# A change to a kernel

A Trainium2 kernel in Tile. Each change is traced through the code before it is run; then its result is given, and at the end why.

## The inputs

From the reference program:

~~~python
D_MODEL = 1024
BATCH = 1
SEQ = 512
DEPTH = 1
CHUNK = 64
Q_BLOCK = 128
ROPE_THETA = 500000.0
EPS = 1e-6
NEG = -1e30
MLA_HEADS = 8
MLA_Q_LORA = 384
MLA_KV_LORA = 256
MLA_NOPE = 64
MLA_ROPE = 32
MLA_V = 64
DSA_HEADS = 8
DSA_HEAD_DIM = 64
DSA_ROT = DSA_HEAD_DIM // 4
IDX_HEADS = 8
IDX_DIM = 64
IDX_ROT = IDX_DIM // 4
DSA_TOPK_MAX = 256
N_GROUPS = 8
EXPERTS_PER_GROUP = 4
N_EXPERTS = N_GROUPS * EXPERTS_PER_GROUP
EXPERT_FF = 256
TOPK_IN_GROUP = 2
IN_SIZES = (
    MLA_Q_LORA,
    MLA_KV_LORA,
    MLA_ROPE,
    DSA_HEADS * DSA_HEAD_DIM,
    DSA_HEADS * DSA_HEAD_DIM,
    DSA_HEADS * DSA_HEAD_DIM,
    IDX_HEADS * IDX_DIM,
    IDX_DIM,
    IDX_HEADS,
    D_MODEL,
    D_MODEL,
)
IN_WIDTH = sum(IN_SIZES)
N_META = 16
CONV_WIDTH = D_MODEL
CONV_KERNEL = 31
RWKV_HEAD = 64
RWKV_HEADS = D_MODEL // RWKV_HEAD
RWKV_WIDTH = RWKV_HEADS * RWKV_HEAD
DECAY_LORA = 64
ICLR_LORA = 64
GATE_LORA = 160
D_FF = 2816
FFN_KERNEL = 3
ALPHA = (2.0 * DEPTH) ** 0.25
def setup_inputs(seed=0):
    out = dict(first_inputs(seed))
    for name, value in second_inputs(seed + 1).items():
        if name != "x":
            out[name + "_2"] = value
    return out
def setup_inputs(seed=0):
    import zlib
    import numpy as np
    out = dict(_drawn_inputs(seed))
    spreads = {}
    factors = {'mla_q_norm_g': 2.944, 'b_router_group': 2.857, 'b_router_expert': 3.609}
    for name, (base, spread) in spreads.items():
        noise = np.random.default_rng([zlib.crc32(name.encode()), seed]).standard_normal(out[name].shape)
        drawn = base * np.exp(spread * noise) if base else spread * noise
        out[name] = __import__('jax').numpy.asarray(drawn.astype(out[name].dtype))
    for name, factor in factors.items():
        out[name] = (out[name] * factor).astype(out[name].dtype)
    return out
~~~

## The kernel

This version passes the check below. Parts that the changes do not touch are left out, as marked.

~~~python
import math
from contextlib import ExitStack
import numpy as np
import concourse.bass as bass
import concourse.tile as tile
from concourse import mybir
from concourse.bass import ds
from concourse._compat import with_exitstack
F32 = mybir.dt.float32
F32R = mybir.dt.float32r
I32 = mybir.dt.int32
AF = mybir.ActivationFunctionType
OP = mybir.AluOpType
# ... lines 14 to 79 left out
def tile_blocks(ctx: ExitStack, tc: tile.TileContext, a, out, dbg=None):
    nc = tc.nc
    V, A, G, TE, SY = nc.vector, nc.scalar, nc.gpsimd, nc.tensor, nc.sync
    X = mybir.AxisListType.X
# ... lines 84 to 86 left out
    sm = front.enter_context(tc.tile_pool(name="small", bufs=1))
    block1 = ExitStack()
    ua, ut, u1 = (block1.enter_context(tc.tile_pool(name=n_, bufs=1, reuse_waits="tile"))
# ... lines 90 to 97 left out
    def U(tag, name, dt=F32, n=512):
        if tag == "H":
            return up.tile([128, 532], dt, name=name, tag=tag, bufs=NU[tag])
        p = {"T": ut, "M": ua, "D": ua, "O": ua, "P": ua}.get(tag, u1)
        return p.tile([128, 512], dt, name=name, tag=tag, bufs=NU[tag])[:, :n]
    def ps(tag, name="ps", n=512):
        return (pm if tag in ("mm", "cb") else pb if tag in ("xg", "ms") else pp).tile([128, 512], F32, name=name, tag=tag, bufs=PS[tag])[:, :n]
# ... lines 105 to 116 left out
    def C(name, rows=128):
        g, o, w = _COFF[name]
        return csts[g][:rows, o:o + w]
    load_consts(0)
    ident = C("ident")
# ... lines 122 to 134 left out
        V.tensor_tensor(l, r, h, op=OP.subtract)
# ... lines 136 to 143 left out
    def wtile1(src, kt, n):
        hs, ls = [], []
# ... lines 146 to 159 left out
        TE.matmul(o, lh, rh, start=start, stop=False)
        TE.matmul(o, lh, rl, start=False, stop=False)
        TE.matmul(o, ll, rh, start=False, stop=stop)
    def rsqrt(x, n, mul, eps):
        p = x.shape[0]
        s = sm.tile([128, 18], F32, name="rsA", bufs=2)[:p, :n]
        y = sm.tile([128, 18], F32, name="rsY", bufs=4)[:p, :n]
        t = sm.tile([128, 18], F32, name="rsT", bufs=2)[:p, :n]
        V.tensor_scalar(s, x, mul, eps, op0=OP.mult, op1=OP.add)
        V.tensor_scalar(y.bitcast(I32), s.bitcast(I32), -0.5, float(0x5f3759df), op0=OP.mult, op1=OP.add)
        for i in range(3):
            V.tensor_tensor(t, y, y, op=OP.mult)
            V.scalar_tensor_tensor(t, t, -0.5, s, op0=OP.mult, op1=OP.mult)
            V.scalar_tensor_tensor(y, t, 1.5, y, op0=OP.add, op1=OP.mult)
        return y
# ... lines 175 to 177 left out
        A.activation(y, x, AF.Sqrt, scale=mul, bias=epst[eps][:p])
# ... lines 179 to 204 left out
    (gmix, gq, gkv, gff), _ = vectors("vec1", [[(a["norm_mix_g"][0], 8), (a["mla_q_norm_g"][0], 3),
                                               (a["mla_kv_norm_g"][0], 2), (a["norm_ffn_g"][0], 8)]])
# ... lines 207 to 221 left out
            p = ps("pt")
# ... lines 223 to 249 left out
        V.tensor_tensor(t[0], x1, co, op=OP.mult)
        V.tensor_tensor(t[1], x_2, si, op=OP.mult)
        V.tensor_tensor(t[2], x_2, co, op=OP.mult)
        V.tensor_tensor(t[3], x1, si, op=OP.mult)
# ... lines 254 to 265 left out
        def body(bp, p, i=i):
# ... lines 267 to 287 left out
    for bp in range(2):
# ... lines 289 to 292 left out
        k2 = U("T", "ki2", n=256).rearrange("p (b s j) -> p b s j", b=2, s=2)
# ... lines 294 to 296 left out
        for s in range(2):
            b = 2 * bp + s
            TE.transpose(p[:, b * 128:(b + 1) * 128], k2[:, s].rearrange("p s j -> p (s j)"), ident)
    evac(kiT, p)
    for bp in range(2):
        for s in range(2):
            b = 2 * bp + s
            for ci, c0, c1, r_ in ((0, 0, 256, rq), (1, 0, 128, rq), (1, 128, 256, rk), (2, 24, 152, rk)):
                v_ = CN[ci, bp][:, s, c0:c1]
                V.tensor_scalar(v_, v_, r_[:, b:b + 1], None, op0=OP.mult)
    cq, ck = [], []
    for lst, gv, f, ci, c0 in ((cq, gq, 0, 0, 0), (cq, gq, 1, 0, 128), (cq, gq, 2, 1, 0),
                               (ck, gkv, 0, 1, 128), (ck, gkv, 1, 2, 24)):
        p = ps("tp")
        for b in range(4):
            TE.transpose(p[:, b * 128:(b + 1) * 128], CN[ci, b // 2][:, b % 2, c0:c0 + 128], ident)
        h_, l_ = U("C", "ch", F32R), U("C", "cl", F32R)
        split_t(h_, l_, p, gv[:, f:f + 1])
        lst.append((h_, l_))
    def heads_fm(c0, tag, name):
        wh, wl = load_w(w_in, c0, 256)
        tms = []
        def body(bp, p):
            d = U("T", "tm").rearrange("p (s c) -> p s c", s=2)
# ... lines 321 to 323 left out
            tms.append(d)
        proj_tm(wh, wl, body)
        res = []
        for f in range(2):
            q = ps("tp")
            for b in range(4):
                TE.transpose(q[:, b * 128:(b + 1) * 128], tms[b // 2][:, b % 2, f * 128:(f + 1) * 128], ident)
            t = U(tag, name)
            evac(t, q)
            res.append(t)
# ... lines 334 to 336 left out
    for bi in (1, 2, 3):
        nk = 128 * (bi + 1)
        sc, wk = (ua.tile([128, nk], F32, name=f"{n_}{bi}") for n_ in ("sc", "wk"))
        for h in range(8):
            if h % 2 == 0:
                pq = [ps("sps", n=nk) for _ in range(2)]
# ... lines 343 to 355 left out
        with tc.high_priority(offset=-PTK):
            for r in range(16):
                m8 = sm.tile([128, 8], F32, name="m8", bufs=2)
                V.max(m8, sc if r == 0 else wk)
                V.match_replace(wk, m8, sc if r == 0 else wk, LOW)
            V.tensor_tensor(wk, wk, sc, op=OP.is_equal)
            V.tensor_scalar(wk, wk, NEG, None, op0=OP.mult)
        sel[bi] = wk
    sel[0] = C("zmask")[:, 384:]
    def attention(bi, qf, kf, v, mask, scale, o_sb):
        nk = 128 * (bi + 1)
        po = ps("po")
        for f in range(2):
            ptbs, ss = [], [ps("sps", n=nk) for _ in range(2)]
# ... lines 370 to 372 left out
            for j in (2 * f, 2 * f + 1):
                s = ss[j % 2]
                st = sm.tile([128, 4], F32, name="st", bufs=5)
# ... lines 376 to 380 left out
                pt = ps("pt", n=nk)
                for kb in range(bi + 1):
                    TE.transpose(pt[:, kb * 128:(kb + 1) * 128], pr[:, kb * 128:(kb + 1) * 128], ident)
                ptb = U("B", "ptb", n=nk)
                evac(ptb, pt)
                ptbs.append(ptb)
# ... lines 387 to 393 left out
    wrt = u1.tile([128, 8, 40], F32, name="wrt")
    SY.dma_start(wrt[:, :, 0:8], kview(a["w_router_group"][0]))
    SY.dma_start(wrt[:, :, 8:40], kview(a["w_router_expert"][0]))
    brt = sm.tile([128, 40], F32, name="brt")
    for c0, nn, src in ((0, 8, a["b_router_group"][0]), (8, 32, a["b_router_expert"][0])):
        SY.dma_start(brt[:, c0:c0 + nn], bass.AP(tensor=src.tensor, offset=src.offset, ap=[[0, 128], [1, nn]]))
    cdr = a["conv_dw_2"][0].rearrange("j c -> (j c)")
    (ln_g, ln_b, mus, w0h, a0h, k_k, k_a, r_k, lxg, lxb, cdb, clg, clb, bgh, l1g, l1b, _, _), vec2 = vectors("vec2", [
# ... lines 402 to 409 left out
        V.tensor_scalar(v_, v_, 0.5, None, op0=OP.mult)
    mu1, k_ah, k_a1 = (cp.tile([128, n_], F32, name=f"vec3{i}") for i, n_ in enumerate((27, 8, 8)))
    V.tensor_scalar(mu1, mus, -1.0, 1.0, op0=OP.mult, op1=OP.add)
    V.tensor_scalar(k_ah, k_a, 0.5, None, op0=OP.mult)
# ... lines 414 to 416 left out
    zm = C("zmask")
    w_uq, w_uk, w_uv = a["w_uq"][0], a["w_uk"][0], a["w_uv"][0]
    def mla_proj(i):
        wh, wl = load_w(w_uq, 384 * i, 384, kt=3)
        qT, kT, va, tq = [], [], [], []
        for b in range(4):
            p = ps("mm", n=384)
# ... lines 424 to 426 left out
            t = U("T", "tq", n=384)
# ... lines 428 to 431 left out
            tq.append(t)
        for h in range(4):
            p = ps("tp")
            for b in range(4):
                TE.transpose(p[:96, b * 128:(b + 1) * 128], tq[b][:, h * 96:(h + 1) * 96], ident)
            t = U("M", "qaT")
            evac(t[:96], p[:96])
            qT.append(t)
        cs = slice(256 * i, 256 * i + 256)
        def src(k0, k1, dst):
            SY.dma_start(dst[:, :2], kview(w_uk)[:, :, cs])
            SY.dma_start(dst[:, 2:], kview(w_uv)[:, :, cs])
        wh, wl = wtile1(src, 4, 256)
        tk = []
        for bp in range(2):
            pk, pv = ps("mm"), ps("mm")
# ... lines 448 to 454 left out
            for s in range(2):
                b = 2 * bp + s
                t = U("T", "tk", n=384)
# ... lines 458 to 460 left out
                tk.append(t)
            t = U("M", "va")
            evac(t, pv)
            va.append(t)
        for h in range(4):
            p = ps("tp")
            for b in range(4):
                TE.transpose(p[:96, b * 128:(b + 1) * 128], tk[b][:, h * 96:(h + 1) * 96], ident)
            t = U("M", "kaT")
            evac(t[:96], p[:96])
            kT.append(t)
        return qT, kT, va
    def split_o(ts, tag):
        res = []
        for t in ts:
            h_, l_ = U(tag, "osh", F32R), U(tag, "osl", F32R)
            halve(t, h_, l_)
            res.append((h_, l_))
        return res
    def mla_attn(qkv):
        qT, kT, va = qkv
        o_sb = [U("O", "oa") for _ in range(2)]
        with tc.high_priority(offset=PAT):
# ... lines 484 to 487 left out
            return split_o(o_sb, "C")
    def dsa_proj(i):
# ... lines 490 to 493 left out
        def body(bp, p):
            t = U("D", "vb")
            evac(t.rearrange("p (s c) -> p s c", s=2), p)
            vb.append(t)
        proj_tm(wh, wl, body)
        return qT, kT, vb
    def dsa_attn(qkv):
        qT, kT, vb = qkv
        o_sb = [U("O", "ob") for _ in range(2)]
        with tc.high_priority(offset=PAT):
# ... lines 504 to 509 left out
    def gates(off, c, tag):
        wh, wl = load_w(w_in, off + 256 * c, 256)
        res = []
        for m in range(2):
            ms = slice(m * 128, (m + 1) * 128)
            pg = ps("mm")
            for k in range(8):
                mm3(pg, wh[k][:, ms], wl[k][:, ms], HH[k], HL[k], k == 0, k == 7)
            t = U(tag, "sg")
            A.activation(t, pg, AF.Sigmoid)
            res.append(t)
        return res
    def oproj(w, c2, osp, body):
        wh, wl = load_w(w, 512 * c2, 512, kt=4)
        for m in range(4):
            ms = slice(m * 128, (m + 1) * 128)
            py = ps("mm")
            for k in range(4):
                mm3(py, wh[k][:, ms], wl[k][:, ms], osp[k][0], osp[k][1], k == 0, k == 3)
# ... lines 529 to 540 left out
        V.tensor_tensor(YA[f], py, YA[f], op=OP.mult)
# ... lines 542 to 545 left out
    for c2 in range(2):
        gb = gates(3816, 2 * c2, "T") + gates(3816, 2 * c2 + 1, "T")
        def body(f, py):
# ... lines 549 to 551 left out
            h_, l_ = U("C", "yh", F32R), U("E", "yl", F32R)
            split_t(h_, l_, t)
            Y.append((h_, l_))
        oproj(a["w_o_b"][0], c2, osb, body)
    x2 = {}
    for b in range(4):
        for s in range(2):
            x2[b, s] = U("H", "x2")
            SY.dma_start(x2[b, s][:, :512], x[b * 128:(b + 1) * 128, s * 512:(s + 1) * 512])
    RS, PLG = [], []
    XD = tc.dram_tile([T1, D], F32, name="rows")
    s8 = sm.tile([128, 8], F32, name="ssf")
    s4 = sm.tile([128, 4], F32, name="ssfs")
    def logits(bp, c):
        if c == 0:
            PLG.append(ps(("tp", "po")[bp]))
        plg = PLG[bp]
        p = ps("pt")
        for b in range(2):
            xb = x2[2 * bp + b, c // 2][:, (c % 2) * 256:(c % 2 + 1) * 256]
            for f in range(2):
                TE.transpose(p[:, (2 * b + f) * 128:(2 * b + f + 1) * 128], xb[:, f * 128:(f + 1) * 128], ident)
# ... lines 574 to 585 left out
    warm = sm.tile([1, 1], F32, name="warm")
    for c in range(4):
# ... lines 588 to 590 left out
        for bp in range(2):
            p = ps("mm")
# ... lines 593 to 606 left out
    lg = sm.tile([128, 4, 40], F32, name="lg")
# ... lines 608 to 620 left out
    ua = ut = u1 = block1.enter_context(tc.tile_pool(name="unitsm", bufs=1, reuse_waits="tile"))
    pp = block1.enter_context(tc.tile_pool(name="psumm", bufs=1, space=PSUM, reuse_waits="tile"))
    pb = block1.enter_context(tc.tile_pool(name="psumd", bufs=1, space=PSUM, reuse_waits="tile"))
    pm = block1.enter_context(tc.tile_pool(name="psumc", bufs=1, space=PSUM, reuse_waits="tile"))
    NU.update({"A": 8, "X": 8, "O": 4, "T": 7, "Z": 4})
    PS.update({"xg": 1, "pg": 2, "py": 2, "ms": 1, "cb": 2})
# ... lines 627 to 631 left out
    w_g, w_u, w_d = a["w_gate"][0], a["w_up"][0], a["w_down"][0]
    def wexp(src, kt):
        n = 1024 // kt
        res = []
        for k0 in range(0, src.shape[1], kt):
            wctr[0] = (wctr[0] + 1) % NWE
            wp, nb = (wa, NWA) if wctr[0] < NWA else (wb, NWE - NWA)
            t = wp.tile([128, 1024], F32, name="we", bufs=nb).rearrange("p (k c) -> p k c", k=kt)
            SY.dma_start(t, src[:, k0:k0 + kt])
            res += [t[:, k] for k in range(kt)]
        return res
    def load_pair(pr_):
        e = 2 * pr_
        def rows4(w):
            return w.rearrange("(s p k) c -> s p k c", s=2, p=128)
        return ([[sum((wexp(rows4(w[e + s])[i], 4) for i in range(2)), []) for s in range(2)] for w in (w_g, w_u)]
                + [[wexp(kview(w_d[e + s]), 1) for s in range(2)]])
    def bcast_row(src, t):
        SY.dma_start(t, bass.AP(tensor=src.tensor, offset=src.offset, ap=[[0, 128], [1, 512]]))
    TB = u1.tile([128, 4, 68], F32R, name="tab")
    V.tensor_copy(TB[:, :, 0::3][:, :, :2], C("tok")[:, :, None].to_broadcast([128, 4, 2]))
    halve(rs4[:, :, None], TB[:, :, 1:2], TB[:, :, 2:3])
    gperm = u1.tile([128, 2, 4], F32, name="gperm")
    SY.dma_start(gperm, a["norm_ffn_g"][0].rearrange("(s p k) -> p s k", s=2, p=128))
# ... lines 656 to 661 left out
    def first_max(v, n, down, name):
        m = st(name + "m", 1)
        V.reduce_max(m, v, axis=X)
        o = st(name + "o", n)
        V.tensor_tensor(o, v, m.to_broadcast([128, 4, n]), op=OP.is_equal)
        V.tensor_tensor(o, o, C(down)[:, None, :].to_broadcast([128, 4, n]), op=OP.mult)
        k = st(name + "k", 1)
        V.reduce_max(k, o, axis=X)
        V.tensor_tensor(o, o, k.to_broadcast([128, 4, n]), op=OP.is_equal)
# ... lines 671 to 680 left out
    V.scalar_tensor_tensor(ig2, o1, LOW, ig, op0=OP.mult, op1=OP.add)
# ... lines 682 to 688 left out
    V.tensor_tensor(d4, o1, o2, op=OP.add)
# ... lines 690 to 693 left out
    ppos = ps("ms")
    f2 = "p b e -> p (b e)"
    TE.matmul(ppos[:, :128], C("tri"), Sl.rearrange(f2), start=True, stop=False)
# ... lines 697 to 701 left out
    cmax = sm.tile([128, 1], F32, name="cmax")
    V.reduce_max(cmax, ppos[:, 128:160], axis=X)
    cnt = sm.tile([128, 1], I32, name="cnt")
    V.tensor_copy(cnt, cmax)
    slot = C("slot")
    def onehots(qd):
        oh = []
        for bp in range(2):
            t = U("T" if qd else "Z", "oh", F32R).rearrange("p (s e j) -> p s e j", s=2, e=4)
            for s in range(2):
                b = 2 * bp + s
                V.tensor_tensor(t[:, s], slot[:, None, :].to_broadcast([128, 4, 64]),
                                pos[:, b, 4 * qd:4 * qd + 4, None].to_broadcast([128, 4, 64]), op=OP.is_equal)
                oh.append(t[:, s].rearrange("p e j -> p (e j)"))
        return oh
    oh0 = onehots(0)
    ex = st("ex", 8)
    V.tensor_tensor(ex, gl, gm.to_broadcast([128, 4, 8]), op=OP.subtract)
    A.activation(ex, ex, AF.Exp)
    sg_ = st("sgr", 1)
    V.reduce_sum(sg_, ex, axis=X)
    V.reciprocal(sg_, sg_)
    w1, w2, e2 = st("w1", 1), st("w2", 1), st("e2x", 1)
    V.tensor_tensor(e2, m2, m1, op=OP.subtract)
    A.activation(e2, e2, AF.Exp)
    V.tensor_scalar(w1, e2, 1.0, None, op0=OP.add)
    V.reciprocal(w1, w1)
    V.tensor_tensor(w2, w1, e2, op=OP.mult)
    V.tensor_tensor(w1, w1, sg_, op=OP.mult)
    V.tensor_tensor(w2, w2, sg_, op=OP.mult)
    c4 = st("c4", 4)
    V.tensor_tensor(c4, o1, w1.to_broadcast([128, 4, 4]), op=OP.mult)
    V.tensor_tensor(d4, o2, w2.to_broadcast([128, 4, 4]), op=OP.mult)
    V.tensor_tensor(c4, c4, d4, op=OP.add)
    spread(Cw, c4)
    if dbg:
        dbg("Cw", Cw)
    halve(Cw, TB[:, :, 4:36], TB[:, :, 36:68])
    A.activation(warm, ex[:1, 0, :1], AF.Silu)
    def gather(pr_, oh):
        pt = ps("ms", n=68)
# ... lines 743 to 762 stand in the diff
            xs = xr[:, 512 * s:512 * s + 512].rearrange("p (f k) -> p k f", k=4)
            for k in range(4):
                TE.transpose(p[:, k], xs[:, k], ident)
# ... lines 766 to 773 stand in the diff
            for k in range(8):
                for s in range(2):
                    TE.matmul(pg[s * 64:(s + 1) * 64, c0:c0 + 256], XG[k][:, s * 64:(s + 1) * 64],
                              w[s][k], start=(k == 0), stop=(k == 7))
        hd = U("T", "hd")
        A.activation(hd[:, :256], pg[:, :256], AF.Silu, scale=cw[:, 0:1])
        V.scalar_tensor_tensor(hd[:, 256:], pg[:, 256:], cw[:, 1:2], hd[:, :256], op0=OP.mult, op1=OP.mult)
        p = ps("ms")
        for f in range(2):
            TE.transpose(p[:, f * 128:(f + 1) * 128], hd[:, 256 + f * 128:256 + (f + 1) * 128], ident)
        hT = U("T", "hT", n=256)
        evac(hT, p[:, :256])
        yp = []
        for hf in range(2):
            py = ps("py")
            for f in range(2):
                for s in range(2):
                    TE.matmul(py[s * 64:(s + 1) * 64], hT[:, f * 128 + s * 64:f * 128 + (s + 1) * 64],
                              wd[s][f][:, hf * 512:(hf + 1) * 512], start=(f == 0), stop=(f == 1))
# ... lines 793 to 800 stand in the diff
            t = U(tags[i], "wo")
            if src.shape[2] == 256:
                SY.dma_start(t.rearrange("p (k c) -> p k c", k=2), src[:, 2 * i:2 * i + 2])
            else:
                SY.dma_start(t, src[:, i // 2, (i % 2) * 512:(i % 2 + 1) * 512])
            res.append(t)
        return res
    nmax = nc.values_load(cnt[0:1, 0:1], min_val=0, max_val=T1)
    with tc.If(nmax > _CAP):
        xp = {}
        for b in range(4):
            for s in range(2):
                xp[b, s] = U("A", "xp")
                SY.dma_start(xp[b, s], XD[b * 128:(b + 1) * 128, s * 512:(s + 1) * 512])
        with tc.For_i(0, E_, 1) as ei:
            wg, wu, wd = (wover(w_[ds(ei, 1)].rearrange("o (k p) c -> p (o k) c", p=128), t_)
                          for w_, t_ in ((w_g, "XXXX"), (w_u, "XXXX"), (w_d, "OOOO")))
            pe_ = sm.tile([128, 4, 3], F32, name="pe_")
            V.tensor_copy(pe_[:, :, 0:1], pos[:, :, ds(ei, 1)])
            V.tensor_copy(pe_[:, :, 1:2], Cw[:, :, ds(ei, 1)])
            for bp in range(2):
                V.tensor_copy(pe_[:, 2 * bp:2 * bp + 2, 2:3], RS[bp][:, :, None])
            for r in range(4):
                oh = U("T", "fo").rearrange("p (b j) -> p b j", b=4)
                sh = sm.tile([128, 8], F32, name="sh", bufs=1)
                for b in range(4):
                    for hf in range(2):
                        V.tensor_scalar(sh[:, 2 * b + hf:2 * b + hf + 1], pe_[:, b, 0:1],
                                        float(BIG + _CAP + 128 * r + 64 * hf), None, op0=OP.subtract)
                        V.tensor_scalar(oh[:, b, hf * 64:(hf + 1) * 64], C("slot64"), sh[:, 2 * b + hf:2 * b + hf + 1],
                                        None, op0=OP.is_equal)
                pg = ps("pg")
                for k in range(8):
                    p = ps("cb", n=128)
                    fs = slice((k % 4) * 128, (k % 4 + 1) * 128)
                    for b in range(4):
                        TE.matmul(p, xp[b, k // 4][:, fs], oh[:, b], start=(b == 0), stop=(b == 3))
                    xg = U("T", "fx", n=128)
                    V.tensor_scalar(xg, p, gff[:, k:k + 1], None, op0=OP.mult)
                    TE.matmul(pg[:, 0:256], xg, wg[k // 2][:, k % 2 * 256:k % 2 * 256 + 256], start=(k == 0), stop=(k == 7), skip_group_check=True)
                    TE.matmul(pg[:, 256:512], xg, wu[k // 2][:, k % 2 * 256:k % 2 * 256 + 256], start=False, stop=(k == 7), skip_group_check=True)
                pc = ps("ms")
                for b in range(4):
                    TE.matmul(pc[:, 0:3], oh[:, b], pe_[:, b], start=(b == 0), stop=(b == 3))
                cw = sm.tile([128, 2], F32, name="fcw", bufs=1)
                V.tensor_copy(cw, pc[:, 1:3])
                V.tensor_tensor(cw[:, 0:1], cw[:, 0:1], cw[:, 1:2], op=OP.mult)
                hd = U("T", "fh")
                A.activation(hd[:, :256], pg[:, :256], AF.Silu, scale=cw[:, 1:2])
                V.scalar_tensor_tensor(hd[:, 256:], pg[:, 256:], cw[:, 0:1], hd[:, :256], op0=OP.mult, op1=OP.mult)
                p = ps("cb")
                for f in range(2):
                    TE.transpose(p[:, f * 128:(f + 1) * 128], hd[:, 256 + f * 128:256 + (f + 1) * 128], ident)
                hT = U("T", "ft", n=256)
                V.tensor_copy(hT, p[:, :256])
                p = ps("cb")
                for b in range(4):
                    TE.transpose(p[:, b * 128:(b + 1) * 128], oh[:, b], ident)
                oT = U("T", "fot")
                V.tensor_copy(oT, p)
                for hf in range(2):
                    py = ps("py")
                    for f in range(2):
                        TE.matmul(py, hT[:, f * 128:(f + 1) * 128], wd[2 * f + hf],
                                  start=(f == 0), stop=(f == 1))
                    yb = U("T", "fy")
                    V.tensor_copy(yb, py)
                    for b in range(4):
# ... lines 869 to 893 stand in the diff
                for hf in range(2):
                    p = ps("cb")
                    for i, (oht, yp) in enumerate(YP):
                        TE.matmul(p, oht[:, bs], yp[hf][0], start=(i == 0), stop=False)
                        TE.matmul(p, oht[:, bs], yp[hf][1], start=False, stop=(i == 1))
                    V.tensor_tensor(xv[b, hf], p, xv[b, hf], op=OP.add)
    gfin = [U("X", "gfin") for _ in range(2)]
    for s in range(2):
        bcast_row(a["final_norm_g"][s * 512:(s + 1) * 512], gfin[s])
    N2 = 528
    TY = 12
    xl, HH, HL = [], [], []
    def entry_stats(b):
        xl.append([U("A", "xl") for _ in range(2)])
        sx, s2, sv = (sm.tile([128, 2], F32, name=n_, bufs=2) for n_ in ("sx", "s2", "sv"))
        mn, rn = sm.tile([128, 1], F32, name="mn", bufs=2), sm.tile([128, 2], F32, name="rn", bufs=2)
        for s in range(2):
            A.activation(U("T", "junk"), xv[b, s], AF.Square, accum_out=s2[:, s:s + 1])
            V.tensor_tensor_reduce(xl[b][s], xv[b, s], gfin[s], 1.0, 0.0, OP.mult, OP.add, sx[:, s:s + 1])
        V.tensor_tensor(mn, sx[:, 0:1], sx[:, 1:2], op=OP.add)
        V.tensor_scalar(mn, mn, -1.0 / D, None, op0=OP.mult)
        for s in range(2):
            A.activation(U("T", "junk"), xl[b][s], AF.Square, bias=mn, accum_out=sv[:, s:s + 1])
        V.tensor_scalar(s2, s2, 1e-5, 0.5 * D * 1e-5 * EPS, op0=OP.mult, op1=OP.add)
        V.tensor_tensor(s2, s2, sv, op=OP.add)
        V.tensor_tensor(rn[:, 0:1], s2[:, 0:1], s2[:, 1:2], op=OP.add)
        A.activation(rn[:, 1:2], rn[:, 0:1], AF.Sqrt, scale=1.0 / D)
        V.reciprocal(rn[:, 0:1], rn[:, 1:2])
        V.tensor_tensor(rn[:, 1:2], mn, rn[:, 0:1], op=OP.mult)
        V.tensor_scalar(xl[b][0], xl[b][0], mn, rn[:, 0:1], op0=OP.add, op1=OP.mult)
        A.activation(xl[b][1], xl[b][1], AF.Identity, scale=rn[:, 0:1], bias=rn[:, 1:2])
    def entry_turn(bp):
        for f in range(0, 8, 2):
            p = ps(("xg", "ms", "cb", "cb")[f // 2])
            for f2 in range(2):
                for b in range(2):
                    TE.transpose(p[:, (2 * f2 + b) * 128:(2 * f2 + b + 1) * 128],
                                 xl[2 * bp + b][f // 4][:, ((f + f2) % 4) * 128:((f + f2) % 4 + 1) * 128], ident)
            for k in range(f, f + 2):
                if bp == 0:
                    HH.append(U("H", "hh", F32R)[:, :N2])
                    HL.append(U("H", "hl", F32R)[:, :N2])
                    halve(mf[:, k], HH[k][:, :16], HL[k][:, :16])
                t = U("T", "hv", n=256)
                q = p[:, (k - f) * 256:(k - f + 1) * 256]
                if k % 2:
                    V.tensor_scalar(t, q, ln_g[:, k:k + 1], ln_b[:, k:k + 1], op0=OP.mult, op1=OP.add)
                else:
                    A.activation(t, q, AF.Identity, scale=ln_g[:, k:k + 1], bias=ln_b[:, k:k + 1])
                cs = slice(16 + bp * 256, 16 + (bp + 1) * 256)
                A.activation(HH[k][:, cs], t, AF.Copy)
                (G if False else V).tensor_tensor(HL[k][:, cs], t, HH[k][:, cs], op=OP.subtract)
# ... lines 946 to 953 left out
    sm = ctx.enter_context(tc.tile_pool(name="small2", bufs=1, reuse_waits="tile"))
    TYN = N2 - TY
# ... lines 956 to 964 left out
    def m2ps(n=264):
        return [m1ps()[:, :n] for _ in range(2)]
# ... lines 967 to 974 left out
    def wtile(pieces, kt, n):
        r = w2p.tile([128, 1024], F32, name="wr", bufs=NU["W"])[:, :kt * n]
        rv = r.rearrange("p (k c) -> p k c", k=kt)
        for ksl, csl, src in pieces:
            SY.dma_start(rv[:, ksl, csl], src)
# ... lines 980 to 1005 left out
    def lerp(ps, mi, rows=128):
# ... lines 1007 to 1009 left out
        for p, q1, q0, d_ in hv(ps, q[:, 1:], q, d):
            A.activation(q1, p[:rows], AF.Copy, scale=mus[:rows, mi:mi + 1])
# ... lines 1012 to 1017 left out
    for m in range(3):
# ... lines 1019 to 1026 left out
        if m == 0:
            A.activation(d[:64], d[:64], AF.Tanh)
            lo_w, lo_a = (UX("L", n_, N2, 5, F32R) for n_ in ("low", "loa"))
            A.activation(lo_w[:64], d[:64], AF.Copy)
            V.tensor_tensor(lo_w[64:], d[:64], lo_w[:64], op=OP.subtract)
            A.activation(lo_a[64:], d[64:], AF.Copy)
            V.tensor_tensor(lo_a[:64], d[64:], lo_a[64:], op=OP.subtract)
            continue
        A.activation(d, d, AF.Tanh, scale=0.5)
        V.tensor_scalar(d, d, 0.5, 0.5, op0=OP.mult, op1=OP.add)
# ... lines 1037 to 1039 left out
        else:
            lo_x = UX("L", "lox", N2, 5, F32R)
            A.activation(lo_x[:32], d, AF.Copy)
            V.tensor_tensor(lo_x[32:64], d, lo_x[:32], op=OP.subtract)
            A.activation(lo_x[64:96], d, AF.Copy)
# ... lines 1045 to 1053 left out
    ARI = [UX("ARI", "ARI", 1024, 2) for _ in range(2)]
    LL = UX("LL", "LL", 2048)
    Q0S = [UX("Q0", "Q0", 256, 2) for _ in range(2)]
    SI = [UX("SI", "SI", 128, 3) for _ in range(3)]
    lwh, lwl = (u2.tile([128, 256], F32R, name=n_, bufs=1) for n_ in ("lwh", "lwl"))
    for t in ARI:
        tv = t.rearrange("p (c x n) -> p c x n", c=4, n=64)
        for o, x_ in ((0, 0), (64, 2)):
            G.tensor_copy(tv[o:o + 64, :, x_], ident[o:o + 64, None, o:o + 64].to_broadcast([64, 4, 64]))
# ... lines 1063 to 1065 left out
    for t in SI:
        G.tensor_copy(t[64:128, 0:64], ident[64:128, 64:128])
        G.tensor_copy(t[0:64, 64:128], ident[0:64, 0:64])
    V.tensor_scalar(lwl, ident[:, 0:1].to_broadcast([128, 256]), 0.0, None, op0=OP.mult)
    LL = c8(LL)
    def stage_p(j, z):
# ... lines 1072 to 1075 left out
        for q in range(3):
# ... lines 1077 to 1080 left out
            rkv.append(lerp(p, 8 * q + j))
        z.r, z.k, z.v = rkv
        lr = u2.tile([128, 256], F32, name="lwr", bufs=1)
        for i, w_ in enumerate((wdu, aup)):
            for p0 in (0, 64):
                SY.dma_start(lr[p0:p0 + 64, i * 128:(i + 1) * 128], w_[:, cs])
        A.activation(lwh, lr, AF.Copy)
        for p0, c0 in ((0, 0), (64, 128)):
            V.tensor_tensor(lwl[p0:p0 + 64, c0:c0 + 128], lr[p0:p0 + 64, c0:c0 + 128], lwh[p0:p0 + 64, c0:c0 + 128],
                            op=OP.subtract)
        gr = u2.tile([128, 256], F32, name="lgr", bufs=1)
        SY.dma_start(gr[:, :128], gup[:128, cs])
        for p0 in (0, 32, 64):
            SY.dma_start(gr[p0:p0 + 32, 128:], gup[128:, cs])
        gh, gl = (u2.tile([128, n_], F32R, name=n__, bufs=2) for n_, n__ in ((256, "lgh"), (128, "lgl")))
        halve(gr[:, :128], gh[:, :128], gl)
        A.activation(gh[:96, 128:], gr[:96, 128:], AF.Copy)
        V.tensor_tensor(gh[64:96, 128:], gr[64:96, 128:], gh[64:96, 128:], op=OP.subtract)
# ... lines 1099 to 1108 left out
        A.activation(lw, lw, AF.Copy, scale=-0.5 * math.exp(-0.5), bias=-0.5 * math.exp(-0.5))
# ... lines 1110 to 1112 left out
        A.activation(an, ka, AF.Copy, scale=-0.5, bias=-0.5)
        A.activation(ka, ka, AF.Identity, scale=k_ah[:, jj], bias=k_a1[:, jj])
        z.lw, z.an, z.ka = lw, an, ka
    def stage_x(j, z):
        jj = slice(j, j + 1)
        r_, k_, v_, lw, an = z.r, z.k, z.v, z.lw, z.an
        P_ = P1("P")
        V.tensor_tensor_scan(lw, smask, lw, 0.0, op0=OP.mult, op1=OP.add)
        A.activation(P_, lw, AF.Exp)
        PC = z.PC = u2.tile([128, 9], F32, name="PC", bufs=3)
        A.activation(PC[:, 0:8], P_[:, 79::64], AF.Copy)
        A.activation(PC[:, 8:9], P_[:, 15:16], AF.Copy)
        iP = lw
        A.activation(iP, lw, AF.Exp, scale=-1.0)
        sq = P1("sq")
        A.activation(sq, k_, AF.Square, scale=k_k[:, jj])
        for s in range(2):
            s_ = slice(s * 264, (s + 1) * 264)
            pn = xps()[:, :264]
            TE.matmul(pn, C("blk"), sq[:, s_], start=True, stop=True)
# ... lines 1133 to 1135 left out
        BK = [c4(UX("BK", "BK", 512, 2)) for _ in range(2)]
# ... lines 1137 to 1139 left out
        for i in range(2):
# ... lines 1141 to 1144 left out
            A.activation(AR[i][:, :, 3, 0:1], kc[:, :, 0:1], AF.Copy, scale=k_k[:, jj])
            V.tensor_tensor(AR[i][:, :, 1], c4(r_[:, t0:t0 + 256]), c4(P_[:, t0:t0 + 256]), op=OP.mult)
        V.scalar_tensor_tensor(AR0[:, 1:16], k_[:, 1:16], k_k[:, jj], P_[:, 0:15], op0=OP.mult, op1=OP.mult)
        A.activation(AR0[:, 0:1], k_[:, 0:1], AF.Copy, scale=k_k[:, jj])
        V.tensor_tensor(AR0[:, 32:48], r_[:, 0:16], P_[:, 0:16], op=OP.mult)
        t = P1("ba")
        V.scalar_tensor_tensor(t, k_, k_k[:, jj], an, op0=OP.mult, op1=OP.mult)
        V.tensor_tensor(t, t, sq, op=OP.mult)
        k2 = z.ka
        V.tensor_tensor(k2, k_, k2, op=OP.mult)
# ... lines 1155 to 1159 left out
        SA = [c8(UX("SA", "SA", 512, 2)) for _ in range(2)]
        QQ = [UX("QQ", "QQ", 1024, 2).rearrange("p (c x n) -> p c x n", c=4, n=64) for _ in range(2)]
        for i in range(2):
            pp_ = [c4(xps()) for _ in range(2)]
            for c in range(4):
                for h in range(2):
                    hs = slice(h * 64, (h + 1) * 64)
                    TE.matmul(pp_[h][:, c], BK[i][hs, c], AR[i][hs, c, 1::2], start=True, stop=True)
            for h in range(2):
                V.tensor_tensor(QQ[i][:, :, 1 + h], pp_[h][:, :, 0:64],
                                C("cmask")[:, None, 64:128].to_broadcast([128, 4, 64]), op=OP.mult)
                V.tensor_tensor(SA[h][:, 4 * i:4 * i + 4], pp_[h][:, :, 64:128],
                                C("cmask")[:, None, 0:64].to_broadcast([128, 4, 64]), op=OP.mult)
            pt = c4(xps())
            for c in range(4):
                TE.transpose(pt[:, c], BK[i][:, c], ident)
            A.activation(QQ[i][:, :, 0::3], pt.rearrange("p c (h n) -> p c h n", h=2), AF.Copy)
# ... lines 1177 to 1179 left out
        for h in range(2):
            p = p0[:64, h * 64:(h + 1) * 64]
            TE.matmul(p, BK0[h * 64:(h + 1) * 64], AR0[h * 64:(h + 1) * 64], start=True, stop=True)
            V.tensor_tensor(SC0[:, h], p, C("cmask0", 64), op=OP.mult)
            A.activation(Q0[:64, 64 + 64 * h:96 + 64 * h], SC0[:, h, 32:64], AF.Copy)
# ... lines 1185 to 1187 left out
        TE.matmul(pv[0:16, 0:128], v_[:, 0:16], C("cen"), start=True, stop=True)
        A.activation(WV0[32:48], pv[0:16, 0:128].rearrange("p (h v) -> p h v", h=2), AF.Copy)
        pv = c4(xps())
        for c in range(4):
            TE.matmul(pv[:, c], v_[:, 16 + 128 * c:144 + 128 * c], C("cen"), start=True, stop=True)
        for o in range(2):
            A.activation(LL[64:128, o::2, 64:192], pv[o * 64:(o + 1) * 64], AF.Copy)
        V.scalar_tensor_tensor(r_, r_, r_k[:, jj], k2, op0=OP.mult, op1=OP.mult)
        bv = z.bv = UX("bv", "bv", N2, 2)
        for s in range(2):
            pb = xps()
            s_ = slice(s * 264, (s + 1) * 264)
            TE.matmul(pb[:, :264], C("blk"), r_[:, s_], start=True, stop=True)
            V.tensor_tensor(bv[:, s_], pb[:, :264], v_[:, s_], op=OP.mult)
        pt = p0[:, 256:384]
        TE.transpose(pt[:64, 0:128], BK0, ident)
        A.activation(Q0[:64].rearrange("p (x n) -> p x n", n=64)[:, 0::3],
                     pt[:64, 0:128].rearrange("p (h n) -> p h n", h=2), AF.Copy)
        RT = c8(UX("RT", "RT", 1024))
        for i in range(2):
            p = c4(xps())
            for c in range(4):
                TE.transpose(p[:64, c], AR[i][:, c, 3], ident)
            for h in range(2):
                hs = slice(h * 64, (h + 1) * 64)
                A.activation(RT[hs, 4 * i:4 * i + 4, hs], p[:64, :, hs], AF.Copy)
# ... lines 1214 to 1218 left out
        for h in range(2):
            hs = slice(h * 64, (h + 1) * 64)
            A.activation(RT[hs, :, 64 - h * 64:128 - h * 64], p[hs], AF.Copy)
# ... lines 1222 to 1226 left out
        A.activation(LV0, p[:, 0:64], AF.Copy)
        NX = UX("NX", "NX", 512, 3).rearrange("p (c w t) -> p c w t", c=8, w=2)
        NX0 = S1("NX0")[:, :64].rearrange("p (w t) -> p w t", w=2)
        id32 = C("id32")
        G.memset(NX0[:, 0], 0.0)
        for h in range(2):
            for q in range(2):
                qs, po_ = slice(q * 32, q * 32 + 32), h * 64 + q * 32
                A.activation(NX[po_:po_ + 32, :, 0], SA[h][qs, :, q * 32:q * 32 + 32], AF.Copy)
            V.tensor_copy(NX0[h * 64:h * 64 + 32, 0], SC0[0:32, h, 0:32])
        for st_ in range(5):
# ... lines 1238 to 1252 left out
            if not last:
                A.activation(nx[:, :, 0], p[:, :, 0], AF.Copy)
            NX = nx
        p0 = xps()
        for st_ in range(4):
# ... lines 1258 to 1271 left out
            if not last:
                A.activation(nx[:, 0], p[:, 0], AF.Copy)
# ... lines 1274 to 1279 left out
        for h in range(2):
            for q in range(2):
                ps_ = slice(h * 64 + q * 32, h * 64 + q * 32 + 32)
                A.activation(X64[ps_, :, q * 32:q * 32 + 32], NX[ps_, :, 1], AF.Copy)
            A.activation(No[h * 64:h * 64 + 32], SA[h][0:32, :, 32:64], AF.Copy)
# ... lines 1285 to 1291 left out
        for h in range(2):
            hi = slice(h * 64 + 32, h * 64 + 64)
            A.activation(ZT[hi], p[hi, :, 0:32], AF.Copy)
# ... lines 1295 to 1300 left out
        for h in range(2):
            lo = slice(h * 64, h * 64 + 32)
            A.activation(X64[lo, :, 32:64], p[lo, :, 0:32], AF.Copy)
# ... lines 1304 to 1307 left out
        for h in range(2):
            A.activation(WV0[:32, h], p[h * 64:h * 64 + 32, 0:64], AF.Copy)
        for i in range(2):
            p = c4(xps())
            for c in range(4):
                for h in range(2):
                    hs = slice(h * 64, (h + 1) * 64)
                    TE.matmul(p[hs, c], X64[hs, 4 * i + c], RT[hs, 4 * i + c], start=True, stop=True,
                              tile_position=(h * 64, h * 64))
            A.activation(LL[0:64, 4 * i:4 * i + 4, 0:128], p[0:64], AF.Copy)
            V.tensor_copy(LL[0:64, 4 * i:4 * i + 4, 128:256], p[64:128])
        GE = z.GE = [UX("GE", "GE", 1024, 4).rearrange("p (c h n) -> p c h n", c=4, h=2) for _ in range(2)]
        for i in range(2):
            for h in range(2):
# ... lines 1322 to 1329 left out
                A.activation(GE[i][vs, :, h], p[vs], AF.Copy)
    def stage_y(j, z):
        jj = slice(j, j + 1)
        Yt = u2.tile([128, 576], F32, name="Yt", tag="Y", bufs=3).rearrange("p (c v) -> p c v", c=9)
        for g in range(3):
            p = yps()[:, :384].rearrange("p (c h v) -> p c h v", c=3, h=2)
            for i in range(3):
# ... lines 1337 to 1342 left out
                if c < 7:
# ... lines 1344 to 1346 left out
                    A.activation(S[64:128, 64:128], p[64:128, i, 1], AF.Copy, scale=pc_[64:128])
# ... lines 1348 to 1353 left out
        V.reduce_sum(vs, sq, axis=X)
# ... lines 1355 to 1357 left out
        for c0, c1 in ((0, 1), (1, 9)):
            pt = c8(yps())
            for c in range(c0, c1):
                for h in range(2):
                    hs, ts = slice(64 * h, 64 * h + 64), slice(64 - 64 * h, 128 - 64 * h)
# ... lines 1363 to 1415 left out
    def ln_fm(ts, body, order):
        hs = [[t[:, s * M2:(s + 1) * M2] for t in ts] for s in range(2)]
# ... lines 1418 to 1452 left out
        return tc.high_priority(offset=tc.cur_priority - (B0 + STEP * j + OFF[stage]))
# ... lines 1454 to 1482 left out
    def U(tag, name, dt=F32):
        return (up if tag == "H" else u3).tile([128, 532], dt, name=name, tag=tag, bufs=NU[tag])
# ... lines 1485 to 1488 left out
    for j in range(7):
        r_, l_, h_ = U("R", "osr")[:, :TYN], U("R", "osl", F32R)[:, :TYN], U("R", "osh", F32R)[:, :TYN]
# ... lines 1491 to 1497 left out
        A.activation(t, t, AF.Silu, scale=clg[:, f:f + 1], bias=clb[:, f:f + 1])
# ... lines 1499 to 1518 left out
    with tc.high_priority(offset=OFF["r"]):
# ... lines 1520 to 1524 left out
        V.tensor_tensor(YR[f], sg, YR[f], op=OP.add)
# ... lines 1526 to 1531 left out
    def wo_half(f, s, wh, wl):
        p = m1ps()[:, :M2]
        cs, hs = slice(s * M2, (s + 1) * M2), slice(TY + s * M2, TY + (s + 1) * M2)
# ... lines 1535 to 1585 left out
    def last_norm(b, sums):
# ... lines 1587 to 1596 left out
        r_ = q[:, 1:2]
# ... lines 1598 to 1669 left out
~~~

## The check

Each version is built for the chip and then run in the instruction-level simulator with its race detector on. The run must end, and the outputs must be finite and agree with the reference within bounds. A version can fail by a data race, a semaphore race, a deadlock, NaN or inf, wrong values, a read of memory that it has not written, or a refusal by the build. The simulator fills memory that was never written with NaN and refuses most reads of bytes that still belong to an earlier tile. Tile gives a tile its slot at its first write; tiles of one tag take their slots in the order in which the code first writes them, while other ready work may be reordered; a deadlock over slots is found when the kernel is built.

## Change 1, to the kernel above

~~~diff
--- before.py
+++ after.py
@@ -743,20 +743,21 @@
         o0 = (pr_ % 2) * 128
         for b in range(4):
             TE.matmul(pt, oh[b][:, o0:o0 + 128], TB[:, b], start=(b == 0), stop=(b == 3))
-        ix = u1.tile([128, 1], I32, name="ix", bufs=4)
+        ix = u1.tile([128, 1], I32, name="ix", bufs=2)
         V.tensor_copy(ix, pt[:, 0:1])
         xr = u1.tile([128, 1024], F32, name="xr", bufs=3)
         G.indirect_dma_start(xr, None, XD[:, :], bass.IndirectOffsetOnAxis(ap=ix[:, :1], axis=0))
-        tb = u1.tile([128, 68], F32, name="tb", bufs=3)
-        A.activation(tb, pt, AF.Copy)
-        oht = U("T", "oht", F32R)
-        V.tensor_scalar(oht, C("iota"), tb[:, 0:1], None, op0=OP.is_equal)
-        cw = sm.tile([128, 2], F32, name="cw", bufs=4)
-        V.tensor_tensor(cw[:, 0:1], tb[:, 1:2], tb[:, 2:3], op=OP.add)
+        cw = u1.tile([128, 3], F32, name="cw", bufs=4)
+        A.activation(cw, pt[:, 0:3], AF.Copy)
+        V.tensor_tensor(cw[:, 0:1], cw[:, 1:2], cw[:, 2:3], op=OP.add)
         for s in range(2):
             hs, e = slice(64 * s, 64 * s + 64), 4 + 2 * pr_ + s
-            V.tensor_tensor(cw[hs, 1:2], tb[hs, e:e + 1], tb[hs, e + 32:e + 33], op=OP.add)
+            A.activation(cw[hs, 1:3], pt[hs, e:e + 33:32], AF.Copy)
+        V.tensor_tensor(cw[:, 1:2], cw[:, 1:2], cw[:, 2:3], op=OP.add)
         V.tensor_tensor(cw[:, 1:2], cw[:, 0:1], cw[:, 1:2], op=OP.mult)
+        V.tensor_copy(cw[:, 2:3], ix)
+        return xr, cw
+    def turn(xr):
         XG = []
         for s in range(2):
             p = ps("xg").rearrange("p (k j) -> p k j", k=4)
@@ -766,8 +767,8 @@
             t = U("X", "xg").rearrange("p (k j) -> p k j", k=4)
             V.tensor_tensor(t, p, gperm[:, s, :, None].to_broadcast([128, 4, 128]), op=OP.mult)
             XG += [t[:, k] for k in range(4)]
-        return oht, cw, XG
-    def pair(pr_, oht, cw, XG):
+        return XG
+    def pair(pr_, cw, XG):
         wg, wu, wd = load_pair(pr_) if pr_ else first
         pg = ps("pg")
         for c0, w in ((0, wg), (256, wu)):
@@ -793,8 +794,12 @@
             h_, l_ = U("O", "yph", F32R), U("Z", "ypl", F32R)
             split_t(h_, l_, py)
             yp.append((h_, l_))
+        oht = U("T", "oht", F32R)
+        V.tensor_scalar(oht, C("iota"), cw[:, 2:3], None, op0=OP.is_equal)
         return oht, yp
     first = load_pair(0)
+    RG = [gather(i, oh0) for i in range(2)]
+    XN = turn(RG[0][0])
     def wover(src, tags):
         res = []
         for i in range(4):
@@ -869,25 +874,37 @@
                         p = ps("cb")
                         TE.matmul(p, oT[:, b * 128:(b + 1) * 128], yb, start=True, stop=True)
                         V.tensor_tensor(xv[b, hf], p, xv[b, hf], op=OP.add)
-    mt = [U("T", "meta")[:16] for _ in range(2)]
-    st6 = sm.tile([16, 12], F32, name="st6")
-    mv = sm.tile([16, 2], F32, name="mv")
-    for s in range(2):
-        SY.dma_start(mt[s], a["meta_tokens_2"][:, s * 512:(s + 1) * 512])
-        V.bn_stats(st6[:, 6 * s:6 * s + 6], mt[s])
-    V.bn_aggr(mv, st6)
-    r_ = rsqrt(mv[:, 1:2], 1, 1.0, 1e-5)
-    pmt = ps("ms")
-    for s in range(2):
-        V.tensor_scalar(mt[s], mt[s], mv[:, 0:1], r_, op0=OP.subtract, op1=OP.mult)
+    def meta_rows():
+        mt = [U("T", "meta")[:16] for _ in range(2)]
+        st6 = sm.tile([16, 12], F32, name="st6")
+        mv = sm.tile([16, 2], F32, name="mv")
+        for s in range(2):
+            SY.dma_start(mt[s], a["meta_tokens_2"][:, s * 512:(s + 1) * 512])
+            V.bn_stats(st6[:, 6 * s:6 * s + 6], mt[s])
+        V.bn_aggr(mv, st6)
+        r_ = rsqrt(mv[:, 1:2], 1, 1.0, 1e-5)
+        pmt = ps("ms")
+        for s in range(2):
+            V.tensor_scalar(mt[s], mt[s], mv[:, 0:1], r_, op0=OP.subtract, op1=OP.mult)
+        for f in range(8):
+            TE.transpose(pmt[:, f * 16:(f + 1) * 16], mt[f // 4][:, (f % 4) * 128:(f % 4 + 1) * 128], ident[:16, :16])
+            V.tensor_scalar(mf[:, f], pmt[:, f * 16:(f + 1) * 16], ln_g[:, f:f + 1], ln_b[:, f:f + 1],
+                            op0=OP.mult, op1=OP.add)
     mf = u1.tile([128, 8, 16], F32, name="mf")
-    for f in range(8):
-        TE.transpose(pmt[:, f * 16:(f + 1) * 16], mt[f // 4][:, (f % 4) * 128:(f % 4 + 1) * 128], ident[:16, :16])
-        V.tensor_scalar(mf[:, f], pmt[:, f * 16:(f + 1) * 16], ln_g[:, f:f + 1], ln_b[:, f:f + 1],
-                        op0=OP.mult, op1=OP.add)
     for qd in range(8):
-        oh = onehots(qd) if qd else oh0
-        YP = [pair(2 * qd + i, *gather(2 * qd + i, oh)) for i in range(2)]
+        YP = []
+        for i in range(2):
+            pr_ = 2 * qd + i
+            if pr_ % 2 == 0 and pr_ < 14:
+                oh = onehots(qd + 1)
+                RG += [gather(pr_ + 2 + k, oh) for k in range(2)]
+            cw = RG[pr_][1]
+            xg = XN
+            if pr_ < 15:
+                XN = turn(RG[pr_ + 1][0])
+            YP.append(pair(pr_, cw, xg))
+        if qd == 2:
+            meta_rows()
         with tc.high_priority(offset=-200):
             for b in range(4):
                 bs = slice(b * 128, (b + 1) * 128)
~~~

### Trace

1. The diff, hunk by hunk.
   - `gather`: `ix` goes from 4 buffers to 2. `tb` disappears. `cw` moves from `sm` [128, 2] to `u1` [128, 3], still 4 buffers. ScalarE now reads `pt` directly into `cw`, including the strided slice `e:e+33:32`. `gather` returns `(xr, cw)`.
   - `turn`: the transposes and the `gperm` scaling become a separate function. It writes PSUM tag `xg` and two tiles of SBUF tag `X`.
   - `pair`: `oht` (tag `T`) is made at its end, from `cw[:, 2:3]`.
   - Before `wover`: `RG = [gather(i, oh0) for i in range(2)]` and `XN = turn(RG[0][0])` are added, so they precede the `tc.If`.
   - Metadata: it moves into `meta_rows`, called after `qd == 2`'s pairs.
   - Main loop: gathers run two pairs ahead and the turn one pair ahead.

2. Values in `gather`. TB column 0 is the token, columns 1 and 2 are the halves of rs4, 4..35 are the high Cw and 36..67 the low Cw. The first ACTIVATE copies columns 0..2, and `cw0 = cw1 + cw2` gives the rs sum, as before. For `pr_ = 0`, s = 0, e = 4 and the slice 4:37:32 names 4 and 36. For `pr_ = 15`, s = 1, e = 35 and 35:68:32 names 35 and 67, the last column of 68. Two elements go into `cw[hs, 1:3]`, so the shapes agree. Partition starts are 0 and 64. The sum and product reproduce the old weight. Every column of `cw` is written before it is read.

3. Does `cw[:, 2:3]` from `ix` still equal the old `tb[:, 0:1]`? `ix` is the int32 copy of `pt[:, 0:1]`, a token number that also indexes XD rows, so it is a whole number of at most 511. The cast back to fp32 is exact, as the Trainium skill's VectorE page says integers are below 2^24. `C("iota")` is compared with the same value. ScalarE and VectorE both read the `pt` bank, and the skill's PSUM page warns that such reads collide if simultaneous; Tile serializes same-bank accesses by two engines within one tensor. That suspicion closes.

4. Slots of `ix`, `xr` and `cw` through the loop. `ix` is read by the indirect DMA and by the last copy of its own gather, both issued before the gather two later needs its slot. `xr` has 3. At pair 0, gathers 2 and 3 are issued with xr0 already turned, leaving xr1, xr2, xr3 live. At pair 2, gathers 4 and 5 reuse xr1 (turned at pair 0) and xr2 (turned at pair 1). At pair 12, gathers 14 and 15 reuse xr11 and xr12; turn(11) is at pair 10 and turn(12) at pair 11. `cw` has 4: gather 4 takes cw0, last read by `oht` in pair 0, which stands earlier. No cycle here.

5. Indices. Gathers are added at pairs 0, 2, .., 12, giving 2 + 14 = 16 entries of `RG`. Turns run for 1..15. `onehots(qd + 1)` reaches 7. All pairs are covered, and pair 15 uses the XN from pair 14.

6. Tags `T`, `Z`, `O`. `T` has 7. One qd writes oh, oh, hd, hT, oht, hd, hT, oht; the eighth may take a slot of oh, whose gathers are earlier in the code. `oh0` uses `Z` (4); four `ypl` tiles follow, and the later ones reuse oh0's slots after gathers 0 and 1. `O` has 4 for four `yph`, freed by the combine. These rotate.

7. Tag `X` in the new placement. `NU.update({"A": 8, "X": 8, ...})` gives 8 slots in `u1`. Each `turn` runs `t = U("X", "xg")` for s = 0, 1: two slots. `XN = turn(RG[0][0])` stands above `def wover` and thus above `with tc.If(nmax > _CAP)`. Its tiles are first read by the matmuls on `XG[k]` in `pair(0, cw, xg)`, in the `qd` loop after the If. So two `X` slots are held across the whole If.

8. What does the If body ask of `X`? `wover(..., "XXXX")` is called for `w_g` and again for `w_u`, each with `t = U(tags[i], "wo")` for i = 0..3: 8 tiles of tag `X`. Can some of them be freed before the last is written? In the r loop, `wg[k // 2]` and `wu[k // 2]` for k = 0..7 are read, and again for r = 1, 2, 3. The matmuls at r = 0 need wu[0] as well as wg[0], and wg[0] is needed again at r = 3. All 8 are live together. Need: 2 + 8 = 10 against 8.

9. Could XN's tiles be freed or delayed? Tiles of one tag get slots in code order, so XN takes two first, then six `wo` tiles take the rest. The seventh, wu[2], waits for a release of an XN tile. That release depends on pair 0's matmuls. Those come after the If, and Tile schedules the If as a discrete unit that outside instructions cannot be interleaved with. Pair 0 cannot enter before the If finishes, and the If cannot finish without wu[2]. The body is built whether or not `nmax` exceeds `_CAP` at run time, so the inputs do not matter.

10. Does the old code have the same tie? There, the `X` tiles of pair 0 were made in `gather` inside the qd loop, after the If; only `first` (tag `we`) and `oh0` (tag `Z`) crossed it, and the If uses tags `A`, `X`, `O`, `T`. Thus the 8 slots sufficed exactly. Lines 627 to 631 are not printed; the printed update sets 8.

11. Other places. `meta_rows` reads `mf`, which is bound before the call, and its `T` tiles find freed slots. `mf` is written at qd = 2, before `entry_turn` uses it. Nothing wrong shows there.

12. Weighing. The arithmetic, indices and rotations of `ix`, `xr`, `cw` close. The two `X` tiles kept across an If that needs all eight form a cycle on every schedule, met while the kernel is built. The forecast is a deadlock over slots.

Verdict before the run: it deadlocks (chance of passing: 5 in 100).

### Result

The version deadlocked.

~~~text
DeadlockException: Deadlock detected!
Tile ps_6090 (needed by I-6091, InstMatmult from kernel.py::766) is waiting for a slot of tag 'xg' of pool 'psumd' (bufs=1); all of that tag's slots are held by ps_6083.
Tile wo_5417 (needed by I-5388, BassTileConditionalBlock from kernel.py::814) is waiting for a slot of tag 'X' of pool 'unitsm' (bufs=8); only 2 of that tag's slots are held (by xg_5365, xg_5372), but this control-flow block can't start until as many are free as its body uses.
Tile we_6188 (needed by I-6189, InstDMACopy from kernel.py::640) is waiting for a slot of tag 'we' (without tag= or offset=, a tile's tag is its name) of pool 'wtsa' (bufs=16); all of that tag's slots are held by we_5298, we_5300, we_5302, we_5304, we_5306, we_5308, we_5310, we_5312, we_5314, we_5316, we_5318, we_5320, we_6172, we_6174, we_6176, we_6178.
Tile we_6462 (needed by I-6463, InstDMACopy from kernel.py::640) is waiting for a slot of tag 'we' (without tag= or offset=, a tile's tag is its name) of pool 'wtsb' (bufs=4); all of that tag's slots are held by we_6180, we_6182, we_6184, we_6186.
If the tiles on a line above must be live at the same time, raise bufs= for their tag or give some of them another tag.
  line 1683, in kernel: with tile.TileContext(nc) as tc:
~~~

## Trying a fix

Steps 7 to 9 found it. `xg_5365` and `xg_5372` are XN's two tiles, leaving 6 of 8 `X` slots where the block at 814, waiting for `wo_5417`, needs 8. The `ps_6090` and `we` waits likely follow. The first turn has to stand after the If.

~~~diff
--- before.py
+++ after.py
@@ -800,5 +800,4 @@
     first = load_pair(0)
     RG = [gather(i, oh0) for i in range(2)]
-    XN = turn(RG[0][0])
     def wover(src, tags):
         res = []
@@ -892,4 +891,5 @@
                             op0=OP.mult, op1=OP.add)
     mf = u1.tile([128, 8, 16], F32, name="mf")
+    XN = turn(RG[0][0])
     for qd in range(8):
         YP = []
~~~

No `X` tile then crosses the If, so its eight fit. In the loop, XN and the next turn hold four of eight. The first two gathers stay ahead of the If, holding two of three `xr`, two of four `cw`, and no tag that its body uses. `ix`, `T`, `Z` and `O` rotate in code order. The remaining risk is a fault hidden by the deadlock, in the two-ahead gathers or in left-out lines; it looks small. Chance of passing: 88 in 100.

The patched version passed the check.

The pass confirms that the two `xg` tiles held across the If were the fault; the patched version was not run on a chip. The patch cures it for the check. It gives up only pair 0's turn ahead of the If. Gathers 0 and 1 stay ahead of it, and inside the loop the turn still runs one pair ahead.

## Why change 1 failed

The rule is in the message: the block "can't start until as many are free as its body uses", so slots held from before it and the slots that the body uses count together.

The two held tiles are freed only by pair 0's matmuls. Those write a `pg` tile, and the body writes its own `pg` tiles earlier in the code under the same tag, so neither can go first.

The kernel before the change was safe because its first `xg` tiles were written after the If.

On a chip. The build stops while the instructions are being ordered, so no program exists and nothing reaches a chip.

The trace in hindsight. Steps 7 to 9 decided it by their count: two `X` tiles held across the If, eight asked for inside, 10 against 8.

Step 9 is false in its mechanism: "six `wo` tiles take the rest. The seventh, wu[2], waits". By the message only 2 slots are held, both by `xg` tiles. The block does not start at all, and it needs all 8 free at once. "the If cannot finish without wu[2]" falls with it: the If never begins. Its reason for pair 0's place is also too weak: a discrete unit forbids interleaving, but the message shows tiles written behind the block, such as ps_6083 and we_6172, already holding slots. What keeps pair 0 back is the order within tag `pg`, which the body uses first.

The deadlock itself settles none of steps 2 to 5. The patched version keeps their `gather` arithmetic, its 16 entries of `RG` and the rotations of `ix`, `xr` and `cw`, and it passed. Step 10 took the value 8 from the printed `NU.update`, with lines 627 to 631 unseen; the message's `bufs=8` confirms it. Its two lists are short, though. `TB` and `gperm` also crossed the If in the old code, and the body also uses the PSUM tags `pg`, `cb`, `ms` and `py`. The count for `X` is unchanged, but the missing `pg` is the tag that keeps pair 0 behind the block. No second fault showed.

To carry over. When a change hoists a producer above a `tc.If` while its reader is held behind the block, as the order within `pg` holds it here, add the slots it holds to the slots that the body uses of the same tag. Count no more than the tag's slots, however many tiles the body writes: one turn of the body's r loop writes more `T` tiles than that tag's 7 slots, and the patched version passes. The block needs all the slots that its body uses for tiles of its own free before it starts, whatever the condition would be at run time.
